# A change to a kernel

A Trainium2 kernel in raw Bass. Each change is traced through the code before it is run; then its result is given, and at the end why.

## The inputs

From the reference program:

~~~python
D_MODEL = 1024
BATCH = 1
SEQ = 512
DEPTH = 1
CHUNK = 64
SSD_HEADS = 16
SSD_HEAD_DIM = 64
SSD_INNER = SSD_HEADS * SSD_HEAD_DIM
SSD_GROUPS = 2
SSD_STATE = 128
SSD_CONV = 4
SSD_SCAN_CHUNK = CHUNK
CONV_DIM = SSD_INNER + 2 * SSD_GROUPS * SSD_STATE
SB_HEADS = 16
SB_HEAD_DIM = 64
SB_INNER = SB_HEADS * SB_HEAD_DIM
SB_BLOCK = 128
N_BRANCH = 2
IN_SIZES = (SSD_INNER, CONV_DIM, SSD_HEADS, SB_INNER, SB_INNER, SB_INNER, SB_INNER, N_BRANCH * D_MODEL)
IN_COLS = sum(IN_SIZES)
EPS = 1e-6
NSA_HEADS = 8
NSA_KV_GROUPS = 2
NSA_HEAD_DIM = 64
CMP_LEN = 32
CMP_STRIDE = 16
CMP_HIDDEN = 128
SLC_LEN = 64
N_SELECT = 16
WINDOW = 512
Q_BLOCK = 128
FORCE_SCORE = 1e4
HGRN_HEADS = 4
HGRN_KEY_DIM = 128
HGRN_VAL_DIM = 128
HGRN_CHUNK = 64
D_FF = -(-8 * D_MODEL // (3 * 256)) * 256
RMS_EPS = 1e-6
NSA_WIDTH = NSA_HEADS * NSA_HEAD_DIM
NSA_KV_WIDTH = NSA_KV_GROUPS * NSA_HEAD_DIM
HGRN_KEY_WIDTH = HGRN_HEADS * HGRN_KEY_DIM
HGRN_VAL_WIDTH = HGRN_HEADS * HGRN_VAL_DIM
def setup_inputs(seed=0):
    out = dict(first_inputs(seed))
    for name, value in second_inputs(seed + 1).items():
        if name != "x":
            out[name + "_2"] = value
    return out
def setup_inputs(seed=0):
    import zlib
    import numpy as np
    out = dict(_drawn_inputs(seed))
    spreads = {}
    factors = {'b_gate': 8.0,
     'd_skip': 2.67,
     'norm_mix_2': 6.008,
     'q_norm_2': 8.0,
     'k_norm_2': 8.0,
     'cmp_pos_k_2': 3.506,
     'hgrn_lb_logits_2': 3.363,
     'hgrn_o_norm_2': 8.0,
     'norm_ffn_2': 16.727,
     'cmp_pos_v_2': 6.54}
    for name, (base, spread) in spreads.items():
        noise = np.random.default_rng([zlib.crc32(name.encode()), seed]).standard_normal(out[name].shape)
        drawn = base * np.exp(spread * noise) if base else spread * noise
        out[name] = jnp.asarray(drawn.astype(out[name].dtype))
    for name, factor in factors.items():
        out[name] = (out[name] * factor).astype(out[name].dtype)
    return out
~~~

## The kernel

This version passes the check below. Parts that the changes do not touch are left out, as marked.

~~~python
from contextlib import ExitStack
import numpy as np
import concourse.bass as bass
from concourse import mybir
ALU = mybir.AluOpType
ACT = mybir.ActivationFunctionType
AX = mybir.AxisListType
F32 = mybir.dt.float32
F32R = mybir.dt.float32r
BF16 = mybir.dt.bfloat16
U8 = mybir.dt.uint8
P = 128
T = 512
D = 1024
NT = T // P
# ... lines 16 to 35 left out
FFP = ((0, 8), (8, 16), (16, 22))
LEVELS = 9
SLICES = 8
SB_LAG = 2
NSA_LAG = 2
SPLIT_LAG = NSA_LAG + 1
UNITS = NH * NT
BLK = 2048
PIECE = 1024
PRODUCTS_OF = {1: ("a11", "b11"), 2: ("a12", "b21"), 3: ("s4", "b22"), 4: ("a22", "t4"), 5: ("s1", "t1"), 6: ("s2", "t2"),
               7: ("s3", "t3")}
PRODUCT_ORDER = (1, 2, 6, 5, 7, 3, 4)
CONTINUES = (6, 7, 3)
# ... lines 49 to 55 stand in the diff
        ends[0] = np.cumsum(weights)
    keyed = [((ends[n][i] - 0.5) / ends[n][-1], n, i, x) for n, s in enumerate(streams) for i, x in enumerate(s)]
    return [x for *_, x in sorted(keyed, key=lambda k: k[:3])]
def plan():
    blocks, tiles, steps, triggers = [], [], [], {}
    def tile(kind, i):
        tiles.append((kind, i))
        return len(tiles) - 1
    whole, halves_of_tokens = [slice(0, T)], [slice(0, T // 2), slice(T // 2, T)]
    def feature(w, spans, kinds, srcs, passes=whole):
        gs = [tile(k, i) for k, i in kinds]
        n = len(blocks)
        parts = [(j, k, cols) for cols in passes for j in range(2) for k in range(NK)]
        blocks.append(dict(w=w, form="feature", spans=spans, k0=0, kn=NK, tiles=gs, srcs=srcs, parts=parts, kb=0,
                           total=NK, closing=True))
        return [("gemm", n, s) for s in range(SLICES)]
    def token_half(w, col, gs, j, src, k0, kn):
        a, n = kn // 2, len(blocks)
        parts = [(t, k, whole[0]) for t in range(NT) for k in range(a)]
        blocks.append(dict(w=w, form="token", spans=[(col, 512)], k0=k0 + j * a, kn=a, tiles=gs, srcs=[src] * 4,
                           parts=parts, kb=j * a, total=kn, closing=j == 1))
        return [("gemm", n, s) for s in range(SLICES)]
    def token(w, col, kind, half, src, k0=0, kn=NK):
        gs = [tile(kind, (t, half)) for t in range(NT)]
        return sum([token_half(w, col, gs, j, src, k0, kn) for j in range(2)], [])
    def products(group, kn):
        out = {}
        for p in PRODUCT_ORDER:
            gs = [tile("down", (group, p, t)) for t in range(2)]
            out[p] = len(blocks)
            parts = [(t, k, whole[0]) for k in range(kn) for t in range(2)]
            if (group, p) == (len(FFP) - 1, PRODUCT_ORDER[-1]):
                parts = [(t, k, whole[0]) for t in range(2) for k in range(kn)]
            blocks.append(dict(w="w_down", form="product", spans=[(0, 512)], k0=0, kn=kn, tiles=gs, srcs=["H"] * 2,
                               parts=parts, kb=0, total=kn, closing=True, group=group, product=p))
            yield [("gemm", out[p], s) for s in range(SLICES)]
    def token_pair(w, kind, src):
        gs = [[tile(kind, (t, half)) for t in range(NT)] for half in range(2)]
        first = sum([token_half(w, 512 * half, gs[half], 0, src[0], 0, NK) for half in range(2)], [])
        second = [token_half(w, 512 * half, gs[half], 1, src[1], 0, NK) for half in range(2)]
# ... lines 96 to 102 left out
    def turn(name, t, half):
        return ("turn", name, t, half, tile("turn", (name, t, half)))
    def normed(names, halves=(0, 1), gap=2):
        done = []
        stages = [(what, name) for name in names for what in ("norm", "apply")] + ([("turn", names[-1])] if halves else [])
        for row in range(gap * (NT - 1) + len(stages)):
            done.append([])
            for t in range(NT):
                if 0 <= row - gap * t < len(stages):
                    what, name = stages[row - gap * t]
                    done[-1] += [turn(name, t, h) for h in halves] if what == "turn" else [(what, name, t)]
        return done
    def head_ends(steps_, fill):
        out = list(steps_)
        for h in range(HH):
            level, end = [next(s for s in out if s[:len(k)] == k) for k in (("level", h, LEVELS), ("hout", h))]
            out.remove(level)
            out.remove(end)
            at = [s[:3] for s in out].index(("level", h, LEVELS - 1))
# ... lines 122 to 124 left out
            at = next(i for i in range(at, len(out)) if out[i][0] == "nsa")
# ... lines 126 to 128 left out
            at = next(i for i in range(at, len(out)) if out[i][0] == "gemm")
            out.insert(at + 1, end)
        return out
    def last_block(steps_, rows_):
        out = [steps_[0]]
        for i, row in enumerate(rows_):
# ... lines 135 to 139 left out
    steps += [("chunk", c, g) for c, g in enumerate(chunks)]
    for j in range(XC // 2):
        block_ = feature("w_in", [(XBC0 + 256 * j, 256)], [("xbc", 2 * j), ("xbc", 2 * j + 1)], "AA")
        if j == 0:
            blocks[0]["parts"] = [(j_, k, whole[0]) for a in (0, NK // 2) for j_ in range(2) for k in range(a, a + NK // 2)]
            block_.append(("small", "dt", tile("dt_t", 0)))
# ... lines 146 to 150 left out
        if j == 1:
            steps.append(("smallturn", "dt", tile("dt", 0)))
# ... lines 153 to 171 left out
    for c in range(NK):
        steps += feature("gate_sb", [(G0 + D + P * c, P), (P * c, P)], [("gate2", c), ("y_sb", c)], "AB")
        if 1 <= c <= NK // 2:
            steps.append(("merge", c - 1))
    for c in range(NK // 2, NK):
        steps.append(("merge", c))
    N, A = (lambda name, t: [("norm", name, t)]), (lambda name, t: [("apply", name, t)])
    turns = lambda name, t: [turn(name, t, h) for h in range(2)]
# ... lines 180 to 192 left out
    steps.append(("pos",))
    qn = token("w_in_2", 0, "qn", 0, "A")
    steps += qn[:8] + last_block(qn[8:], normed(["qk"], ()))
    steps.append(("small", "gates", tile("gates_t", 0)))
# ... lines 197 to 201 left out
    steps.append(("smallturn", "gates", tile("gates", 0)))
# ... lines 203 to 208 left out
        hs += weave(levels[:7], head(h + 1) if h + 1 < HH else []) + levels[7:]
    hg = token("w_in_2", HG0, "hg", 0, "A")
    units = range(UNITS + SPLIT_LAG + 1)
    steps += hs[:1] + cmps[-1:] + head_ends(weave([("nsa", u) for u in units], hs[1:]), hg[:2])
    steps += weave(hg[2:8], sum(normed(["hgrn"], (), 1), []))
    first, o = token_pair("w_out_2", "out2", "BB")
    steps += hg[8:] + [turn("hgrn", 0, 1)] + first[:2] + [turn("hgrn", 1, 1)] + first[2:4]
    steps += [turn("hgrn", 2, 1)] + first[4:6] + [turn("hgrn", 3, 1)] + first[6:]
    ff = lambda c, a, passes: feature("w_gate_up", [(P * c, P), (DFF + P * c, P)], [("ff_gate", (c, c - a)), ("ff_up", (c, c - a))],
                                      "AA", passes)
    steps += o[0] + o[1] + o[2] + N("ffn", 0) + o[3][:1] + A("ffn", 0) + o[3][1:] + o[4] + turns("ffn", 0) + N("ffn", 1)
    steps += o[5][:1] + A("ffn", 1) + o[5][1:] + o[6] + N("ffn", 2) + turns("ffn", 1) + o[7] + A("ffn", 2) + N("ffn", 3)
# ... lines 221 to 248 stand in the diff
        triggers.setdefault(m, ([(m - 1, 0), (m - 1, 2)], [(m - 1, 2), (m - 1, 4)]))
    return blocks, tiles, steps, triggers
def sliced(b, s):
    n = len(b["parts"])
    return b["parts"][s * n // SLICES:(s + 1) * n // SLICES]
def opened(b, s):
    return [b["tiles"][j] for j, k, cols in sliced(b, s) if k == 0 and b["kb"] == 0 and cols.start == 0]
def closed(b, s):
    return [b["tiles"][j] for j, k, cols in sliced(b, s) if k == b["kn"] - 1 and b["closing"] and cols.stop == T]
BLOCKS, TILES, STEPS, TRIGGERS = plan()
NB = len(BLOCKS)
ROUND_AT, REST_AT = {}, {}
for m, ats in TRIGGERS.items():
    for i in range(2):
        ROUND_AT.setdefault(ats[0][i], []).append((m, i))
        REST_AT.setdefault(ats[1][i], []).append((m, i))
READER = {"dt_t": "S", "gates_t": "S", "xbc": "S", "dt": "V", "z": "V", "k": "S", "q": "S", "v": "S", "gate": "S", "y_ssd": "V",
          "z_sb": "V", "gate2": "S", "y_sb": "V", "out1": "V", "kv": "S", "qn": "S", "kcv": "S", "gates": "S",
          "turn_qk": "V", "hi": "S", "hg": "V", "hq": "V", "hf": "V", "level": "V", "hout": "S", "out2": "V",
          "ff_gate": "V", "ff_up": "V", "down": "V"}
class Ring:
    def __init__(self, size):
        self.size, self.ends, self.count, self.at = size, [], {"V": 0, "S": 0}, {}
    def use(self, key, reader):
        self.count[reader] += 1
        self.at[key] = len(self.ends)
        self.ends.append((reader, self.count[reader]))
# ... lines 276 to 280 left out
def gates_of(h):
    return [TILES.index((kind, h)) for kind in ("hq", "hf")] if 0 < h < HH else []
LATE_GATES = [g for h in range(HH) for g in gates_of(h)]
def plan_tiles():
    begun, done, ended, end = [], [], [], {}
    for s in STEPS:
        if s[0] == "gemm":
            begun += opened(BLOCKS[s[1]], s[2])
            done += closed(BLOCKS[s[1]], s[2])
            ended += [g for g in closed(BLOCKS[s[1]], s[2]) if g not in LATE_GATES and TILES[g][0] != "down"]
        elif s[0] == "take":
            ended += BLOCKS[s[1]]["tiles"]
        elif s == ("feed", 0):
            begun += [g for g, (kind, _) in enumerate(TILES) if kind == "x_t"]
        elif s[0] == "chunk":
            done.append(s[2])
            end[s[2]] = ("split", s)
        elif s[0] in ("turn", "small", "smallturn", "qkturn", "level", "hout"):
            begun.append(s[-1])
            done.append(s[-1])
            if s[0] == "level":
                if s[2] > 0:
                    ended.append(level_tile(s[1], s[2] - 1))
                if s[2] == LEVELS - 1:
                    ended += gates_of(s[1] + 1)[:1]
                if s[2] == LEVELS:
                    ended.append(level_tile(s[1], LEVELS))
            elif s[0] == "hout":
                ended += gates_of(s[1] + 1)[1:] + [s[-1]]
            elif s[0] == "turn":
                end[s[-1]] = ("split", s)
            else:
                ended.append(s[-1])
    count = {"V": 0, "S": 0}
    for g in ended:
        who = READER[TILES[g][0]]
        count[who] += 1
        end[g] = (who, count[who])
    bank, before = {}, {}
    groups = {"x_t": (0, 1, 2, 3, 4, 5, 6, 7), "turn": (4, 6, 7), "dt": (7,), "level": (2, 3), "hout": (2, 3), "turn_qk": (2, 3, 5), "hq": (0, 1), "hf": (0, 1),
              "gate": (1, 2, 0), "y_ssd": (1, 2, 0)}
    uses, last = {}, {}
    for g in begun:
        kind, at = TILES[g]
        banks = groups.get(kind, (0, 1, 2, 3))
# ... lines 326 to 333 left out
        if kind == "turn" and at[0] in ("mix", "ffn", "hgrn"):
            name, t, half = at
            banks = (4 + 2 * (t - 2) + half,) if name == "ffn" and t >= 2 else (t + 4 * (1 - half),)
        if (kind, at) == ("ff_gate", (0, 0)):
            uses[banks] = -1
        i = uses[banks] = uses.get(banks, -1) + 1
        bank[g] = banks[i % len(banks)]
        before[g] = last.get(bank[g])
# ... lines 342 to 346 left out
def plan_aux():
    ring = Ring(2)
    for s in STEPS:
# ... lines 350 to 353 left out
        if s[0] == "ssd":
            _, c, part = s
# ... lines 356 to 369 left out
SIGMOID = {"z", "gate", "z_sb", "gate2", "hg", "hq", "hf", "ff_gate"}
CONSUMER = {"z": 0, "gate": 1, "z_sb": 0, "gate2": 1, "hg": 0, "hq": 0, "hf": 0, "ff_gate": 1}
SIG_TILES = sorted((g for g, (kind, _) in enumerate(TILES) if kind in SIGMOID), key=DONE.get)
FILLS = {"y": "B", "mix": "A", "hgrn": "B", "ffn": "A"}
ROWS = {"y": "ssd_norm", "mix": "norm_mix", "ffn": "norm_ffn"}
SQUARED = ("x", "y", "mix", "ffn")
# ... lines 376 to 378 left out
for order in (NORMS, APPLIED):
    order.insert(max(i for i, x in enumerate(order) if x[0] == "qk") + 1, ("kc", 0))
# ... lines 381 to 383 left out
def chunk_of(c):
    group = next(i for i, (a, e) in enumerate(FFP) if a <= c < e)
    return (group, *divmod(c - FFP[group][0], 2))
def plan_splits():
    order, need, last = [], {}, {}
    def done(key, dst, chunks, tokens=range(NT)):
        order.append(key)
# ... lines 391 to 393 left out
    for s in STEPS:
        if s[0] == "turn":
            done(s, FILLS[s[1]], range(4 * s[3], 4 * s[3] + 4), [s[2]])
        if s[0] in ("merge", "chunk"):
            done(s, merged_in(s[1]) if s[0] == "merge" else "A", [s[1]])
        if s[0] == "nsa" and s[1] > SPLIT_LAG and (s[1] - SPLIT_LAG - 1) % NH == NH - 1:
            done(s, "B", range(4), [(s[1] - SPLIT_LAG - 1) // NH])
        if s[0] == "hsplit":
            group, pair, second = chunk_of(s[1])
            for names in ((("a12", "a22"), SUMS_OF_H) if second else (("a11",),)):
                order.append((*s, names[0]))
                for name in names:
                    last[name, group, pair] = len(order)
# ... lines 407 to 409 left out
        if s[0] == "gemm":
            b = BLOCKS[s[1]]
            for j, k, cols in sliced(b, s[2]):
                if b["form"] == "product":
                    need[s[1], j, k, 0] = last[PRODUCTS_OF[b["product"]][0], b["group"], k]
# ... lines 415 to 417 left out
            for g in closed(b, s[2]):
                kind, i = TILES[g]
                if kind in SPLIT_TILES:
                    done(("tile", g), SPLIT_TILES[kind], [i])
    return order, need
SPLITS, SPLIT_NEED = plan_splits()
PRODUCTS = [s for s in SPLITS if s[0] in ("tile", "merge")]
class Columns:
    def __init__(self, spans):
        self.spans, self.width = {}, 0
        for name, n in spans:
            self.spans[name] = slice(self.width, self.width + n)
            self.width += n
    def at(self, name):
        return self.spans[name]
CST = Columns([("ident", P), ("tri", P), ("ones", 64), ("pick", 64), ("norm_pre", NK)])
CSTB = Columns([("ident", P), ("strict", P), ("after", P)])
VEC = Columns([("b_gate", 16), ("conv_w", 48), ("conv_b", 12), ("dt_bias", 16), ("a_log", 16), ("d_skip", 16),
               ("q_norm", 1), ("k_norm", 3), ("lower", 8),
               ("fold_dt", SH), ("fold_gates", 24)])
CST2 = Columns([("w2", 2 * HD), ("pos", CL), ("heads", 4), ("one", 64)])
CMASK0 = 484
ARENA = 24576
STAT = 628
BANK_LOGITS, BANK_WT, BANK_O = 4, 6, 7
BANKS_STICK = (7, 3)
WARMING = 14
# ... lines 445 to 450 stand in the diff
def block_of(kind):
    return min(n for n, b in enumerate(BLOCKS) if TILES[b["tiles"][0]][0] == kind)
SHIFTS = [(block_of("v") + 4, 0), (block_of("v") + 5, 1)]
def end_of(kind, i=None):
    ends = [END[g] for g, (k, j) in enumerate(TILES) if k == kind and i in (None, j)]
    return max(ends)
T_READY = [sum(s[0] == "tile" for s in PRODUCTS[:p + 1]) for p in range(len(PRODUCTS))]
def emit(nc, dram, spill, out):
    ctx = ExitStack()
    with ctx:
        def sb(name, shape, dt=F32):
            return ctx.enter_context(nc.sbuf_tensor(name, shape, dt))
# ... lines 463 to 474 left out
        cst = sb("cst", [P, CST.width])
        cstb = sb("cstb", [P, CSTB.width], BF16)
        vec = sb("vec", [P, VEC.width])
        zerob = sb("zerob", [P, 2], BF16)
        stat = sb("stat", [P, STAT])
        arena = sb("arena", [P, ARENA])
        rounded_arena = nc.alloc_sbuf_tensor_at("rounded_arena", [P, ARENA], F32R, offset=nc.sbuf_base - 4 * ARENA)
        def mem(kb, shape, of=arena):
# ... lines 483 to 506 left out
        after = cstb[:, CSTB.at("after")]
# ... lines 508 to 528 left out
        def head_rows(h):
            return slice(HD * (h % 2), HD * (h % 2) + HD), slice(HD * (1 - h % 2), HD * (1 - h % 2) + HD)
# ... lines 531 to 535 left out
        rows = {"y": mem(48, [D]), "mix": mem(80, [D]), "ffn": mem(0, [D])}
# ... lines 537 to 589 left out
        raw = {name: mem(kb, [BLK]) for name, kb in (("b11", 0), ("b12", 8), ("b21", 16), ("b22", 24), ("t1", 32))}
        raw.update(t2=raw["b11"], t3=raw["b12"], t4=raw["b21"])
# ... lines 592 to 633 left out
        s_hi, s_lo = sem("s_weights_hi"), sem("s_weights_lo")
# ... lines 635 to 637 left out
        s_split = sem("s_chunk_split")
# ... lines 639 to 643 left out
        s_ss, s_rec, s_rt, s_norm = sem("s_squares"), sem("s_mean"), sem("s_root"), sem("s_normed")
# ... lines 645 to 671 left out
        s_raw = {name: sem("s_quarter_" + name) for name in QUARTERS}
        s_tsum = sem("s_weights_summed")
# ... lines 674 to 681 left out
        def width(n):
            return BLOCKS[n]["kn"] * sum(c for _, c in BLOCKS[n]["spans"])
        def piece(n, i):
            return slice(PIECE * i, min(PIECE * i + PIECE, width(n)))
        def used_by_pe(n):
            if BLOCKS[n]["closing"]:
                return s_tile, DONE[BLOCKS[n]["tiles"][-1]]
            return s_blk, sum(not b["closing"] for b in BLOCKS[:n + 1])
        def ended(g):
            who, n = END[g]
            if who == "split":
                return s_split, SPLITS.index(n) + 1
            return s_end[who], n
        def sigmoid_ready(g):
            if READER[TILES[g][0]] == "S":
                return ended(g)
            return s_sg, sum(READER[TILES[x][0]] == "V" for x in SIG_TILES[:SIG_TILES.index(g) + 1])
# ... lines 699 to 701 left out
        def norm_no(name, t):
            return APPLIED.index((name, t)) + 1
        def norm_cols(name, t):
            n = {"y": 2, "qk": 12, "kc": 2, "hgrn": 4}.get(name, 1)
            return n * t, n
        def tile_of(kind, i):
            return TILES.index((kind, i))
        block = ctx.enter_context(nc.Block())
        @block.sync
        def _(sp):
            by_token = lambda ap: ap.rearrange("(a p) d -> p a d", p=P)
            for t in range(NT):
                if t == 1:
                    sp.dma_start(cst[:, :], dram["cst"]).then_inc(s_ident, 16)
# ... lines 716 to 731 stand in the diff
                    cols = piece(n, i)
                    sp.dma_start(wraw[i][:, 0:cols.stop - cols.start], dram["wblk"][at][:, cols]).then_inc(s_w[i], 16)
                    if (n, i) in SHIFTS:
                        half = SHIFTS.index((n, i))
                        src, dst = vt[:, :, 512 * half:512 * half + 512], v_before[half]
                        sp.wait_ge(*ended(tile_of("v", (NT - 1, half))))
                        sp.wait_ge(s_y, NT)
                        if half == 1:
                            sp.wait_ge(s_split, max(SPLITS.index(x) for x in SPLITS if x[:2] == ("turn", "y")) + 1)
                        sp.dma_start(dst[1:113, :, :], src[0:112, :, :]).then_inc(s_vs[half], 16)
                        sp.dma_start(dst[113:P, :, :], src[112:P - 1, :, :]).then_inc(s_vs[half], 16)
                        sp.dma_start(dst[0:1, 1:NT, :], src[P - 1:P, 0:NT - 1, :]).then_inc(s_vs[half], 16)
                if n == 1:
                    sp.dma_start(vec[:, :], dram["vec"]).then_inc(s_cst, 16)
                    sp.dma_start(cstb[:, :], dram["cstb"]).then_inc(s_cst, 16)
                if n == block_of("z") + 3:
                    sp.wait_ge(s_yd, 4 * NT)
                    sp.wait_ge(s_xd, 2 * NT)
                    sp.dma_start(rows["y"], dram["ssd_norm"]).then_inc(s_row["y"], 16)
                if n == LATE:
                    sp.wait_ge(s_pv, SH * NT)
                    sp.dma_start(xres, by_token(dram["x"])).then_inc(s_res, 16)
                    sp.dma_start(npost, dram["norm_post"]).then_inc(s_res, 16)
                if n == LATE + 2:
                    sp.dma_start(rows["mix"], dram["norm_mix"]).then_inc(s_row["mix"], 16)
                    sp.dma_start(w1[0].rearrange("p a b -> p (a b)"), dram["w1k"]).then_inc(s_late, 16)
                if n == LATE + 4:
                    sp.dma_start(w1[1].rearrange("p a b -> p (a b)"), dram["w1v"]).then_inc(s_late, 16)
                    sp.dma_start(cst[:, P:P + CST2.width], dram["cst2"]).then_inc(s_late, 16)
                    sp.dma_start(cstb[:, CSTB.at("after")], dram["upto"]).then_inc(s_late, 16)
                    sp.dma_start(stat[:, CMASK0:CMASK0 + P], dram["cmask"]).then_inc(s_late, 16)
                    sp.dma_start(swraw[:, :], dram["w_gates"]).then_inc(s_sw, 16)
                if n == block_of("kcv") + 1:
                    for t in range(NT):
                        sp.wait_ge(s_norm, norm_no("out1", t))
                        sp.dma_start(by_token(spill)[:, t, :], xres[:, t, :]).then_inc(s_spill, 16)
                    sp.wait_ge(s_norm, norm_no("mix", NT - 1))
                    sp.dma_start(onorm, dram["onorm"]).then_inc(s_hc, 16)
                if n == block_of("hi") + 1:
                    sp.wait_ge(s_norm, norm_no("kc", 0))
                    sp.wait_ge(s_gelu, 2)
                    sp.dma_start(halves, dram["halves"]).then_inc(s_hc, 16)
                if n == block_of("out2"):
                    sp.wait_ge(*ended(tile_of("hout", HH - 1)))
                    sp.wait_ge(s_split, SPLITS.index(("nsa", UNITS + SPLIT_LAG)) + 1)
                    sp.wait_ge(s_spill, 16 * NT)
                    sp.dma_start(x2, by_token(spill)).then_inc(s_back, 16)
                    sp.dma_start(rows["ffn"], dram["norm_ffn"]).then_inc(s_row["ffn"], 16)
            for p, (rows_half, cols_half) in ((2, (0, 0)), (7, (1, 1)), (3, (0, 1)), (4, (1, 0))):
                for t in range(2):
                    sp.wait_ge(*ended(tile_of("down", (len(FFP) - 1, p, t))))
                    t_, cols = 2 * rows_half + t, slice(512 * cols_half, 512 * cols_half + 512)
# ... lines 784 to 786 left out
        def _(pe):
            def mm(o, lhsT, rhs, start, stop, **kw):
                return nc.tensor.matmul(o, lhsT, rhs, start=start, stop=stop, **kw)
            def free_bank(g):
                if BEFORE[g] is not None:
                    pe.wait_ge(*ended(BEFORE[g]))
                if TILES[g][0] == "z_sb" and BANK[g] == BANKS_STICK[1]:
# ... lines 794 to 800 left out
            def need_split(n):
                if n > split[0]:
                    pe.wait_ge(s_split, n)
                    split[0] = n
            def second_piece(n):
                b = BLOCKS[n]
                if b["form"] == "product":
                    return next(s for s in range(SLICES) if any(k >= PIECE // 512 for _, k, _ in sliced(b, s)))
                return 4 if n == 0 else 2 if b["form"] == "feature" and len(b["parts"]) == 2 * NK else 1
            def gemm(n, s):
                b, slot = BLOCKS[n], n % 2
                if s == 0:
                    pe.wait_ge(s_hi, 2 * n + 1)
                    pe.wait_ge(s_lo, 2 * n + 1)
                if s == second_piece(n):
                    pe.wait_ge(s_hi, 2 * n + 2)
                    pe.wait_ge(s_lo, 2 * n + 2)
                for j, k, cols in sliced(b, s):
                    g = b["tiles"][j]
# ... lines 820 to 847 left out
            def turn(name, t, half, g):
                src = {"y": xs, "mix": xn, "hgrn": mixt, "ffn": xn}[name]
                pe.wait_ge(*((s_hg, t + 1) if name == "hgrn" else (s_norm, norm_no(name, t))))
# ... lines 851 to 855 left out
            def feed(t):
# ... lines 857 to 860 left out
                pe.wait_ge(s_norm, norm_no("x", t))
# ... lines 862 to 884 left out
            def qkturn(i, g):
                pe.wait_ge(s_norm, norm_no("qk", NT - 1))
                free_bank(g)
                for t in range(NT):
                    src = qn_[:, t, i, :] if i < 4 else kst[:, t, P * (i - 4):P * (i - 4) + P]
                    last = nc.tensor.transpose(bank[BANK[g]][:, P * t:P * t + P], src, ident)
                last.then_inc(s_tile, 1)
            def compress(i):
# ... lines 893 to 912 left out
                if i == 3:
                    pe.wait_ge(s_norm, norm_no("kc", 0))
# ... lines 915 to 939 left out
            def nsa(u):
# ... lines 941 to 954 left out
                def summed(v, b):
                    qt, h = divmod(v, NH)
                    out_ = bank[BANK_O]
# ... lines 958 to 1046 left out
            def xturn(c):
                pe.wait_ge(s_cx, c + 1)
                ps = free_aux(("xturn", c))
                src = cx[:, c % 2, :] if c < 8 else bct[:, c - 8, :]
# ... lines 1051 to 1171 left out
        def _(act):
# ... lines 1173 to 1178 left out
            def round_weights(n, i):
# ... lines 1180 to 1184 left out
                if BLOCKS[n]["form"] == "product":
                    group, name = BLOCKS[n]["group"], PRODUCTS_OF[BLOCKS[n]["product"]][1]
                    if name in QUARTERS:
                        act.wait_ge(s_raw[name], 16 * group + 16)
                    else:
                        act.wait_ge(s_tsum, len(SUMS) * group + SUMS.index(name) + 1)
                    A(whi[n % 2][:, cols], raw[name][:, cols], ACT.Copy).then_inc(s_hi, 1)
                    return
                act.wait_ge(s_w[i], 16 * (LOADED.index(n) + 1))
# ... lines 1194 to 1201 left out
            def sigmoid(g, kind, i):
# ... lines 1203 to 1205 left out
                if k >= 2:
                    o = SIG_TILES[k - 2]
                    act.wait_ge(*ended(o + CONSUMER[TILES[o][0]]))
# ... lines 1209 to 1221 left out
            def tile(g):
# ... lines 1223 to 1243 left out
                if kind == "kv":
                    src = ps[:, :].rearrange("p (a b c) -> p a b c", b=2, c=P)
# ... lines 1246 to 1248 left out
                    A(vpad[:, i[0], :, P:P + HD], src[:, :, 1, HD:P], ACT.Copy).then_inc(s_end["S"], 1)
# ... lines 1250 to 1276 left out
            def hsplit(c):
                group, pair, second = chunk_of(c)
                if group and c < FFP[group][0] + 2:
                    act.wait_ge(s_tile, DONE[tile_of("down", (group - 1, PRODUCT_ORDER[-1], 1))])
# ... lines 1281 to 1287 left out
            def root(name, t):
                act.wait_ge(s_rec, NORMS.index((name, t)) + 1)
# ... lines 1290 to 1292 left out
            def norm(name, t):
# ... lines 1294 to 1297 left out
                if name == "mix":
                    act.wait_ge(s_norm, norm_no("out1", t))
                if name == "ffn":
                    act.wait_ge(*ended(tile_of("out2", (t, 1))))
                src, junk = {"x": (xt, junks["x"]), "y": (xs, junks["y"]), "mix": (xres, xn), "ffn": (x2, xn)}.get(name, (0, 0))
# ... lines 1303 to 1307 left out
                elif name in SQUARED:
                    A(junk[:, t, :], src[:, t, :], ACT.Square, accum_out=nss[name][:, t:t + 1]).then_inc(s_ss, 1)
            def turn(name, t, half, g):
# ... lines 1311 to 1387 left out
            def nsa(u):
# ... lines 1389 to 1422 left out
                if w >= 0 and w % NH == NH - 1:
                    qt = w // NH
                    act.wait_ge(s_npv, 2 * w + 2)
                    if qt >= 1:
                        act.wait_ge(s_split, SPLITS.index(("nsa", NH * qt + SPLIT_LAG)) + 1)
# ... lines 1428 to 1432 left out
            for s in STEPS:
# ... lines 1434 to 1439 left out
                if s[0] == "small":
                    if s[1] == "gates":
                        A(nsq[:, 0:1], unit, ACT.Gelu_apprx_tanh)
                        act.wait_ge(s_norm, norm_no("qk", NT - 1))
# ... lines 1444 to 1501 left out
                if s[0] == "ssd" and s[2] < 4:
                    _, c, j = s
# ... lines 1504 to 1522 left out
        def _(dve):
# ... lines 1524 to 1534 left out
            def rest_of_weights(n, i):
# ... lines 1536 to 1539 left out
                if BLOCKS[n]["form"] == "product":
                    v.tensor_tensor(wlo[n % 2][:, cols], raw[PRODUCTS_OF[BLOCKS[n]["product"]][1]][:, cols],
                                    f32(whi[n % 2][:, cols]), ALU.subtract).then_inc(s_lo, 1)
                    return
                v.tensor_tensor(wlo[n % 2][:, cols], wraw[i][:, 0:cols.stop - cols.start], f32(whi[n % 2][:, cols]),
                                ALU.subtract).then_inc(s_lo, 1)
# ... lines 1546 to 1570 left out
            def tile(g):
# ... lines 1572 to 1602 left out
                if kind == "hg":
                    dve.wait_ge(*sigmoid_ready(g))
                    link(v.tensor_tensor(hgt[:, i[0], :], ps[:, :], sgt[:, SIG_TILES.index(g) % 2, :], ALU.mult))
                    dve.sem_inc(s_end["V"], 1)
                    dve.wait_ge(s_norm, norm_no("hgrn", i[0]))
                    v.tensor_tensor(mixt[:, i[0], :], mixt[:, i[0], :], hgt[:, i[0], :], ALU.mult).then_inc(s_hg, 1)
                if kind == "hq":
# ... lines 1610 to 1614 left out
                    v.scalar_tensor_tensor(hset[i % 2][0], sgt[:, SIG_TILES.index(g) % 2, :], 1.0, ps[:, :], ALU.add, ALU.mult)\
                        .then_inc(s_end["V"], 1)
                if kind == "hf":
                    dve.wait_ge(*sigmoid_ready(g))
                    _, hk_, pre, suf = hset[i % 2]
                    link(v.tensor_scalar(pre, sgt[:, SIG_TILES.index(g) % 2, :], lbn[:, i:i + 1], lbs[:, i:i + 1],
# ... lines 1621 to 1625 left out
                if kind == "out1":
                    t, half = i
                    cols = slice(512 * half, 512 * half + 512)
                    dve.wait_ge(s_res, 32)
                    dve.wait_ge(s_osq, OUT1.index(g) + 1)
# ... lines 1631 to 1637 left out
                if kind == "ff_gate":
                    dve.wait_ge(*sigmoid_ready(g))
                    sg = sgt[:, SIG_TILES.index(g) % 2, :]
                    link(v.tensor_tensor(sg, sg, ps[:, :], ALU.mult))
                    dve.sem_inc(s_end["V"], 1)
                if kind == "ff_up":
# ... lines 1644 to 1647 left out
                    sg = sgt[:, SIG_TILES.index(g - 1) % 2, :]
# ... lines 1649 to 1651 left out
                if kind == "z_sb":
                    k = SIG_TILES.index(g)
                    p = PRODUCTS.index(("tile", g))
# ... lines 1655 to 1663 left out
                    v.tensor_tensor(b_lo[:, i, :], tt[:, p % 2, :], f32(b_hi[:, i, :]), ALU.subtract).then_inc(s_split, 1)
            def rounded_of_h(c):
                return 3 * (c // 2) + (3 if c % 2 else 1)
            def hsplit(c):
                group, pair, second = chunk_of(c)
                h = htt[c % 4]
                if not second:
                    dve.wait_ge(s_hround, rounded_of_h(c))
                    v.tensor_tensor(first_lo[:, pair, :], h[:, 0:half_chunk], f32(first_hi[:, pair, :]), ALU.subtract).then_inc(s_split, 1)
                    return
                before = htt[(c - 1) % 4]
                a11, a21 = before[:, 0:half_chunk], before[:, half_chunk:T]
                a12, a22 = h[:, 0:half_chunk], h[:, half_chunk:T]
                dve.wait_ge(s_h, c + 1)
                v.tensor_tensor(hsum[:, 2, :], a11, a21, ALU.subtract)
                link(v.tensor_tensor(hsum[:, 0, :], a21, a22, ALU.add))
                link(v.tensor_tensor(hsum[:, 1, :], hsum[:, 0, :], a11, ALU.subtract))
                v.tensor_tensor(hsum[:, 3, :], a12, hsum[:, 1, :], ALU.subtract).then_inc(s_hsum, 1)
                dve.wait_ge(s_hround, rounded_of_h(c) - 1)
                v.tensor_tensor(other_lo[:, :, pair, :], h.rearrange("p (a b) -> p a b", b=half_chunk),
                                f32(other_hi[:, :, pair, :]), ALU.subtract).then_inc(s_split, 1)
                dve.wait_ge(s_hround, rounded_of_h(c))
                v.tensor_tensor(sums_lo[:, :, pair, :], hsum, f32(sums_hi[:, :, pair, :]), ALU.subtract).then_inc(s_split, 1)
# ... lines 1687 to 1693 stand in the diff
                    else:
# ... lines 1695 to 1700 stand in the diff
            def take(n):
                b = BLOCKS[n]
                earlier = [m for m in PRODUCT_AT.values() if m < n]
                for t, g in enumerate(b["tiles"]):
                    dve.wait_ge(s_tile, DONE[g])
                    if earlier:
                        dve.wait_ge(*ended(BLOCKS[max(earlier)]["tiles"][t]))
                    for rows_half, cols_half in TAKES[b["product"]]:
                        x = x2[:, 2 * rows_half + t, 512 * cols_half:512 * cols_half + 512]
                        last = v.tensor_tensor(x, x, bank[BANK[g]][:, :], ALU.subtract if b["product"] == 4 else ALU.add)
                    last.then_inc(s_end["V"], 1)
            def norm(name, t):
                a, n = norm_cols(name, t)
                r = nss[name][0:32 if name == "kc" else P, a:a + n]
                w = {"y": 512, "qk": HD, "kc": HD, "hgrn": P}.get(name, D)
                if name == "out1":
                    dve.wait_ge(*ended(tile_of("out1", (t, 1))))
                    dve.wait_ge(s_osq, OUT1.index(tile_of("out1", (t, 1))) + 1)
                    link(v.tensor_tensor(r, sso[:, 2 * t:2 * t + 1], sso[:, 2 * t + 1:2 * t + 2], ALU.add))
                elif name in SQUARED:
                    dve.wait_ge(s_ss, sum(x[0] in SQUARED for x in NORMS[:NORMS.index((name, t)) + 1]))
                elif name == "qk":
# ... lines 1723 to 1730 left out
                elif name == "kc":
# ... lines 1732 to 1741 left out
            def apply(name, t):
                a, n = norm_cols(name, t)
                r = nss[name][0:32 if name == "kc" else P, a:a + n]
                dve.wait_ge(s_rt, norm_no(name, t))
# ... lines 1746 to 1754 left out
                if name in ("mix", "ffn"):
                    src = {"mix": xres, "ffn": x2}[name]
                    last = v.scalar_tensor_tensor(xn[:, t, :], src[:, t, :], r, rows[name], ALU.mult, ALU.mult)
# ... lines 1758 to 1772 left out
                last.then_inc(s_norm, 1)
            def split_turned(s, dst, chunks, t, bank_):
                ts = slice(P * t, P * t + P)
                hi, lo = ACTS[dst]
                dve.wait_ge(s_round, TURNS.index(s) + 1)
                v.tensor_tensor(lo[:, chunks, ts], bank_[:, :].rearrange("p (a b) -> p a b", b=P), f32(hi[:, chunks, ts]),
                                ALU.subtract).then_inc(s_split, 1)
# ... lines 1780 to 2064 left out
            for s in STEPS:
# ... lines 2066 to 2069 left out
                if s[0] == "chunk":
                    c, g = s[1:]
                    dve.wait_ge(s_round, TURNS.index(s) + 1)
                    v.scalar_tensor_tensor(a_lo[:, c, :], bank[BANK[g]][:, :], cst[:, CST.at("norm_pre")][:, c:c + 1],
                                           f32(a_hi[:, c, :]), ALU.mult, ALU.subtract).then_inc(s_split, 1)
# ... lines 2075 to 2136 left out
                if s[0] == "merge":
                    c = s[1]
                    dve.wait_ge(s_tround, PRODUCTS.index(s) + 1)
                    hi, lo = ACTS[merged_in(c)]
                    v.tensor_tensor(lo[:, c, :], mg[:, c, :], f32(hi[:, c, :]), ALU.subtract).then_inc(s_split, 1)
        @block.gpsimd
        def _(pool):
# ... lines 2144 to 2153 left out
            for s in STEPS:
# ... lines 2155 to 2185 left out
                if s[0] == "pos":
                    pool.wait_ge(s_norm, norm_no("mix", NT - 1))
# ... lines 2188 to 2200 left out
def lay_out(x, norm_pre, w_in, b_gate, conv_w, conv_b, dt_bias, a_log, d_skip, ssd_norm, w_ssd_proj, w_sb_proj,
# ... lines 2202 to 2208 left out
    for n, b in enumerate(BLOCKS[n] for n in LOADED):
        src = w[b["w"]]
# ... lines 2211 to 2216 left out
    quarters = np.zeros((len(FFP) * 4, P, BLK), w_in.dtype)
# ... lines 2218 to 2222 left out
    cols = lambda a: a.reshape(-1, P).T
# ... lines 2224 to 2269 left out
def kernel(**inputs):
# ... lines 2271 to 2274 left out
    dram = {name: nc.dram_tensor("in_" + name, a.shape, mybir.dt.from_np(a.dtype), kind="ExternalInput").ap()
# ... lines 2276 to 2281 left out
~~~

## The check

Each version is built for the chip and then run in the instruction-level simulator with its race detector on. The run must end, and the outputs must be finite and agree with the reference within bounds. A version can fail by a data race, a semaphore race, a deadlock, NaN or inf, wrong values, a read of memory that it has not written, or a refusal by the build. The simulator fills memory that was never written with NaN and refuses most reads of bytes that still belong to an earlier tile. The race detector takes semaphore waits and drains, with what follows from them, as order. Queue order serves between TensorE's matmuls and transposes, except in the row-tile case below; on another engine it does not order a compute instruction's write after an earlier compute instruction's read, whatever the distance. It also counts as data races, when nothing orders them, two engines on one PSUM bank and 32-partition quadrant, reads included; two matmuls from different row tiles of one tiling mode into one bank and quadrant; and two Pool instructions in which different Q7 cores both read or both write the same 16 partitions, the cores being counted from each operand's start partition. A wait on an engine's compute instruction covers its earlier compute instructions. Most reads of SBUF or PSUM bytes last written under another tensor's name are refused, padding included.

## Change 1, to the kernel above

~~~diff
--- before.py
+++ after.py
@@ -49,7 +49,7 @@
 PAIR = {1: 0, 6: 0, 7: 0, 4: 0, 2: 1, 5: 1, 3: 1}
 TAKES = {1: ((0, 0),), 2: ((0, 0),), 6: ((0, 1),), 5: ((1, 1),), 7: ((1, 0), (1, 1)), 3: ((0, 1),), 4: ((1, 0),)}
 QUARTERS = ("b11", "b12", "b21", "b22")
-SUMS = ("t1", "t3", "t2", "t4")
+SUMS = ("t1", "t2", "t3", "t4")
 def weave(*streams, weights=None):
     ends = [np.arange(1, len(s) + 1) for s in streams]
     if weights:
@@ -221,28 +221,28 @@
     ff0, ff1 = [ff(c, 0, halves_of_tokens) for c in range(2)]
     steps += ff0[:1] + A("ffn", 3) + ff0[1:4] + turns("ffn", 2) + turns("ffn", 3) + ff1[:4] + ff0[4:] + ff1[4:]
     H = lambda *cs: [("hsplit", c) for c in cs]
-    last_block_, untaken, unsplit = [], [], [0, 1]
+    untaken, unsplit = [], [0, 1]
     for group, (a, e) in enumerate(FFP):
+        woven = group + 1 < len(FFP)
         for c in range(max(a + 3 * (group > 0), 2), e):
             f = ff(c, a, whole)
-            sums = {a + 4: [("tsum", group, 0)], a + 5: [("tsum", group, 1)]}.get(c, [])
+            sums = [("tsum", group, 0)] if c == e - 2 else []
             steps += f[:2] + untaken + H(*unsplit) + f[2:4] + sums + f[4:]
             untaken, unsplit = [], [c]
-        steps[-2:-2] = [("tsum", group, 2)]
+        steps[-2:-2] = [("tsum", group, 1)]
         made = products(group, (e - a) // 2)
-        n0 = len(blocks)
-        for i, p in enumerate(PRODUCT_ORDER):
+        for p in PRODUCT_ORDER:
             m = next(made)
-            done = m[:2] + untaken + (H(*unsplit) if i == 0 else []) + m[2:]
-            if i == 0:
-                unsplit = []
-            steps += done[:-1] + ([("tsum", group, 3)] if p == 2 else []) + done[-1:]
+            if p == 1 and not woven:
+                untaken, unsplit = H(*unsplit), []
+            sums = {6: [("tsum", group, 2)], 7: [("tsum", group, 3)]}.get(p, [])
+            steps += m[:2] + untaken + m[2:-1] + sums + m[-1:]
             untaken = [("take", m[0][1])]
-            if group + 1 < len(FFP) and p in (1, 6, 7):
+            if woven and p in (1, 6, 7):
                 c = FFP[group + 1][0] + (1, 6, 7).index(p)
                 f = ff(c, e, whole)
-                steps += f[:3] + untaken + f[3:]
-                untaken, unsplit = [], unsplit + [c]
+                steps += f[:3] + untaken + (H(*unsplit) if p == 1 else []) + f[3:]
+                untaken, unsplit = [], (unsplit if p > 1 else []) + [c]
         list(made)
     steps += untaken
     for m in range(1, len(blocks)):
@@ -445,6 +445,12 @@
 OUT1 = sorted((g for g, (kind, _) in enumerate(TILES) if kind == "out1"), key=DONE.get)
 LATE = min(n for n, b in enumerate(BLOCKS) if TILES[b["tiles"][0]][0] == "z_sb") + 1
 LOADED = [n for n, b in enumerate(BLOCKS) if b["form"] != "product"]
+LAST_OF = {"b12": 7, "b22": 3, "b21": 4}
+QUARTERS_AT = {}
+for group, (a, e) in enumerate(FFP):
+    for c, name in zip(range(e - 4, e) if e - a == 8 else (e - 3, e - 3, e - 2, e - 1), ("b11", "b12", "b22", "b21")):
+        n = next(n for n, b in enumerate(BLOCKS) if TILES[b["tiles"][0]] == ("ff_gate", (c, c - a)))
+        QUARTERS_AT.setdefault(n, []).append((group, name))
 PRODUCT_AT = {(b["group"], b["product"]): n for n, b in enumerate(BLOCKS) if b["form"] == "product"}
 MERGE_AFTER = max(n for n, b in enumerate(BLOCKS) if b["w"] == "gate_sb")
 TURNS = [s for s in SPLITS if s[0] in ("turn", "nsa", "chunk")]
@@ -716,16 +722,17 @@
                 sp.dma_start(xt[:, t, :], by_token(dram["x"])[:, t, :]).then_inc(s_x[t], 16)
             sp.dma_start(swraw[:, 0:NK * SH], dram["w_dt"]).then_inc(s_sw, 16)
             for at, n in enumerate(LOADED):
-                for group, (a, _) in enumerate(FFP):
-                    if BLOCKS[n]["w"] == "w_gate_up" and TILES[BLOCKS[n]["tiles"][0]][1][0] == a + 3:
-                        if group == 0:
-                            sp.wait_ge(s_norm, norm_no("ffn", NT - 1))
-                            sp.wait_ge(s_split, max(SPLITS.index(x) for x in SPLITS if x[:2] == ("turn", "ffn")) + 1)
-                        else:
-                            sp.wait_ge(s_lo, 2 * PRODUCT_AT[group - 1, PRODUCT_ORDER[-1]] + 2)
-                        for q, name in enumerate(QUARTERS):
-                            cols = slice(0, width(PRODUCT_AT[group, 1]))
-                            sp.dma_start(raw[name][:, cols], dram["quarters"][len(QUARTERS) * group + q][:, cols]).then_inc(s_raw[name], 16)
+                for group, name in QUARTERS_AT.get(n, ()):
+                    if group == 0:
+                        sp.wait_ge(s_norm, norm_no("ffn", NT - 1))
+                        sp.wait_ge(s_split, max(SPLITS.index(x) for x in SPLITS if x[:2] == ("turn", "ffn")) + 1)
+                    elif name == "b11":
+                        sp.wait_ge(s_tsum, len(SUMS) * group)
+                    else:
+                        sp.wait_ge(s_lo, 2 * PRODUCT_AT[group - 1, LAST_OF[name]] + 2)
+                    cols = slice(0, width(PRODUCT_AT[group, 1]))
+                    src = dram["quarters"][len(QUARTERS) * group + QUARTERS.index(name)]
+                    sp.dma_start(raw[name][:, cols], src[:, cols]).then_inc(s_raw[name], 16)
                 for i in range(2):
                     if n >= 1:
                         sp.wait_ge(s_lo, 2 * LOADED[at - 1] + i + 1)
@@ -1687,7 +1694,7 @@
             def tsum(group, i):
                 cols = slice(0, width(PRODUCT_AT[group, 1]))
                 r = {name: ap[:, cols] for name, ap in raw.items()}
-                out_, left, right = (("t1", "b12", "b11"), ("t3", "b22", "b12"), ("t2", "b22", "t1"), ("t4", "t2", "b21"))[i]
+                out_, left, right = (("t1", "b12", "b11"), ("t2", "b22", "t1"), ("t3", "b22", "b12"), ("t4", "t2", "b21"))[i]
                 for name in (left, right):
                     if name in QUARTERS:
                         dve.wait_ge(s_raw[name], 16 * group + 16)
@@ -1695,6 +1702,8 @@
                         dve.wait_ge(s_tsum, len(SUMS) * group + SUMS.index(name) + 1)
                 if out_ == "t3":
                     dve.wait_ge(s_tsum, len(SUMS) * group + 1)
+                if out_ == "t1" and group:
+                    dve.wait_ge(s_lo, 2 * PRODUCT_AT[group - 1, 5] + 2)
                 if out_ in ("t2", "t4"):
                     dve.wait_ge(s_lo, 2 * PRODUCT_AT[group, 1 if out_ == "t2" else 2] + 2)
                 v.tensor_tensor(r[out_], r[left], r[right], ALU.subtract).then_inc(s_tsum, 1)
~~~

### Trace

1. The diff, hunk by hunk.
 - `SUMS` becomes t1, t2, t3, t4, which swaps the `s_tsum` thresholds of t2 and t3.
 - `plan()`: tsum 0 moves to c == e-2, tsum 1 sits before the last two slices of chunk e-1, and tsums 2 and 3 go in products 6 and 7. In groups 0 and 1 the last chunk's `hsplit` moves into the first woven feature block.
 - New `LAST_OF` and `QUARTERS_AT` give each quarter its own load point.
 - SP: a separate wait per quarter on `s_tsum` or `s_lo`, then DMAs into b11, b12, b22, b21.
 - `tsum`: the tuple order follows `SUMS`.
 - `tsum`: t1 gains a wait on the previous group's product 5.

2. Aliases. t2 lives in b11 (kb 0), t3 in b12 (kb 8), t4 in b21 (kb 16); b22 is at kb 24 and t1 at kb 32. Product order is 1(b11), 2(b21), 6(t2), 5(t1), 7(t3), 3(b22), 4(t4). The largest width is 4*512 = 2048 columns, equal to `BLK`; group 2 uses 1536.

3. Do `s_tsum` counts match production order? In each group the steps give tsum 0 (chunk e-2), 1 (chunk e-1), 2 (product 6), 3 (product 7). DVE raises 4g+1 to 4g+4 as t1, t2, t3, t4. ACT waits `SUMS.index(name) + 1`: t2 at 4g+2, t1 at 4g+1, t3 at 4g+3, t4 at 4g+4. Names and numbers agree, and the tuple in `tsum` was permuted with them.

4. t2 in group 0. It is inserted between slices 5 and 6 of c=7 and waits `s_lo` at 2*PRODUCT_AT[0,1]+2. The printed trigger default places product 1's rests at (m-1,2) and (m-1,4), and block m-1 is c=7. Both precede slice 6 on DVE, so the self-wait is met. The lo subtraction reads whi, so ACT's copy of b11 is finished too. The other reader of b11, t1's subtraction, is covered by the `s_tsum` wait on t1. Old index 2 was also t2 at this place.

5. t3 overwrites b12. Its only earlier engine reader is t1, covered by `s_tsum >= 4g+1`; no product uses b12 directly. t3 reads b22 and b12 after their `s_raw` waits. Is it in time? Product 7 is rounded during product 5's block, while t3 stands before the last slice of product 6, so DVE reaches it first. In group 2 products 6 and 5 are adjacent, and the order still holds.

6. t4 overwrites b21 after `s_lo` of product 2, reading t2 (`s_tsum >= 4g+2`) and b21 (`s_raw`). It stands in product 7. Product 4 is rounded in product 3's block, which is later. No wait points forward.

7. `QUARTERS_AT`. For group 0, `range(4, 8)` gives b11@4, b12@5, b22@6, b21@7. For group 1 it is 12 to 15. Group 2 has e-a = 6, so 19, 19, 20, 21. The key `("ff_gate", (c, c - a))` matches woven chunks as well as plain ones, since `ff(c, e, whole)` passes the next group's start. `next` therefore finds a block every time. These are feature blocks, so all are in `LOADED`.

8. First-read timing. In group 0, t1 at c=6 needs b11 and b12, issued before the weights of c=4 and c=5. Weights of c=7 wait for c=6's lo, made during c=5, so b22 and b21 can be issued before c=7 needs its weights. t2 at c=7 needs b22, which is issued. ACT wants b11 at (c=7, 0), also issued. Product 2 wants b21 during c=8, issued before c=7's weights. In group 2, b11 and b12 come before c=19, t1 is at c=20, b22 before 20 and b21 before 21. No cycle shows.

9. Reuse of b11 by the next group: `s_tsum >= 4*group` means the previous t4. t4 is later on DVE than product 6's lo, which reads t2 in b11, and that lo followed ACT's hi copy. A wait on t4 covers these, and t4's own read. The shorter-looking wait is sufficient.

10. Reuse of the others.
 - b12 waits product 7's lo: t3's last use, with t1 and t3 earlier on DVE.
 - b22 waits product 3's lo: t2 and t3 are earlier.
 - b21 waits product 4's lo: the last use of t4.
 - SP meets the group 1 waits at c=12 to 15, and product 4 of group 0 precedes c=11, so nothing blocks. For group 2 the loads at c=19 wait for product 7 of group 1 (t4 and its lo), whose work does not need c=19's weights.

11. Does t1 overwrite a live t1? The old load wait on the last product has gone. The added `s_lo, 2 * PRODUCT_AT[group - 1, 5] + 2` covers ACT's and DVE's reads for product 5 and the earlier t2 subtraction. In group 0, DVE waits `s_raw` for b11 and b12, whose DMAs follow `s_norm` and `s_split` of ffn, as in the old order.

12. `s_raw` race: each quarter's second increment follows every wait on its first. b21's last wait is in t4, before product 4's lo. b12's is in t3, before product 7's. b11's ACT wait precedes product 1's hi. b22's precedes product 3's hi. No wait can be met by the wrong increment.

13. Moved hsplit(7): now after slice 2 of c=8. Does product 1 need it? `PRODUCTS_OF[1]` is a11, and chunk 7 is `second`, giving only a12, a22 and sums. a11 pair 3 comes from hsplit(6), in c=7. Product 2 (a12) opens after c=8, so `last` holds its key. In group 2, `untaken` becomes H(21) after product 1's slice 2, before product 2.

14. Cycle check there: DVE's take(1) and ACT's rounding of product 2 precede hsplit(7), and both may need PE to finish product 1. PE does not need hsplit(7) for that. Take positions and bank order are unchanged. 

15. Rings. hsplit(7) reads `htt[3]` and `htt[2]`. c=8 writes `htt[0]` and c=9 writes `htt[1]`; c=10 and c=11 overwrite 2 and 3 after the split. The waits inside `ff_up` are left out. `hsum` rewritten in hsplit(7) follows `dve.wait_ge(s_h, c + 1)`, met by tile 7, which lies after hsplit(5)'s reads on DVE. hsplit(15) in c=16 precedes tile 17, so hsplit(17) is covered too.

16. `unsplit` bookkeeping: p=1 gives [8], p=6 [8,9], p=7 [8,9,10], all issued in c=11. No chunk is lost or doubled. Group 1 splits of chunks 8 and 9 still wait for product 4's last tile of group 0.

17. Weighing: no fault is found. The riskiest access is the earlier-released DMA into b11 over t2, closed by `sp.wait_ge(s_tsum, len(SUMS) * group)` and DVE's queue coverage. The t1 rewrite is closed by its new `s_lo` wait. The remaining risk is in the unprinted `htt` waits. The forecast is a pass.

Verdict before the run: it passes the check (chance of passing: 87 in 100).

### Result

The version passed the check. It also gave the right result on a Trainium2 chip.

## Why change 1 passed

A near version failed with a data race:

~~~text
RaceCondition: Single-core race (core 0)
WRITE(arena) without proper synchronization with prior op READ(arena) which is DVE instruction #1138, but this WRITE is only synchronized with DVE instructions through #1137. The current op is SDMA packets on HWDGE queue of SP (qSPDynamicHW) engines 0,1,2,3,4,5,6,7,8,9,10,11,12,13,14,15 (#186 on engine 0).
Prior Instruction I-13184 : DVE TensorTensor wait:S[s_weights_lo]>=148 out=[dt.float32@arena_set+4096:[[24576, 128], [1, 2048]]] in=[dt.float32@arena_set:[[24576, 128], [1, 2048]], dt.float32@arena_set+4096:[[24576, 128], [1, 2048]]] op=AluOpType.subtract  update:S[s_weights_summed]++1
[cut]
~~~

From that version to this one:

~~~diff
--- before.py
+++ after.py
@@ -446,5 +446,5 @@
 LATE = min(n for n, b in enumerate(BLOCKS) if TILES[b["tiles"][0]][0] == "z_sb") + 1
 LOADED = [n for n, b in enumerate(BLOCKS) if b["form"] != "product"]
-LAST_OF = {"b11": 6, "b12": 7, "b22": 3, "b21": 4}
+LAST_OF = {"b12": 7, "b22": 3, "b21": 4}
 QUARTERS_AT = {}
 for group, (a, e) in enumerate(FFP):
@@ -727,4 +727,6 @@
                         sp.wait_ge(s_norm, norm_no("ffn", NT - 1))
                         sp.wait_ge(s_split, max(SPLITS.index(x) for x in SPLITS if x[:2] == ("turn", "ffn")) + 1)
+                    elif name == "b11":
+                        sp.wait_ge(s_tsum, len(SUMS) * group)
                     else:
                         sp.wait_ge(s_lo, 2 * PRODUCT_AT[group - 1, LAST_OF[name]] + 2)
~~~

The riskiest place is the early reload of b11. `raw.update(t2=raw["b11"], ...)` puts t2 in those bytes, and t2 has two late uses in a group: the rounding for product 6 (ACT's hi copy and DVE's lo subtraction), and `("t4", "t2", "b21")`, which now runs before the last slice of product 7. The near version had `"b11": 6` in `LAST_OF`, so the wait placed before that reload was only for product 6's lo. DVE runs t4 after that.

The message fits this exactly. The prior DVE instruction I-13184 reads arena at 0 and +4096, writes +4096 and increments `s_weights_summed`: t4 = t2 - b21. The SDMA write was ordered only through #1137, one short of #1138.

The passing version waits `sp.wait_ge(s_tsum, len(SUMS) * group)`. For the next group that count is the previous group's t4 increment, since each group makes four. A wait on an engine's compute instruction covers its earlier compute instructions, so product 6's lo is covered too, and the lo subtraction reads ACT's rounded copy.

The other quarters need only `LAST_OF`: b12 ends with product 7, b22 with 3, b21 with 4, and their sums come earlier on DVE. The new t1 wait on product 5 guards t1's rewrite. The deciding rule, that a DMA write must be ordered after every earlier read of its bytes, comes from the check and the message.

The trace in hindsight. The forecast was right. Step 9 decided it: "`s_tsum >= 4*group` means the previous t4", which covers "t4's own read"; that is the very read the near version left open. Steps 10 and 11 correctly close the other reloads and the t1 rewrite.

Step 13 has one false detail: "H(21) after product 1's slice 2". `m[:2] + untaken` puts it after slice 1, counted from 0 as in step 4; the conclusion that it precedes product 2 stands.

Step 15 leaned on left-out `htt` waits, as step 17 admits; the pass settles that doubt for the simulator.

To carry over. When one coarse wait before reloading aliased buffers is split into a wait per buffer, list every reader of every name that shares the bytes, including sums moved later in the schedule, and wait on the one that comes last, and also on any other reader that a wait on it does not cover.
